# Two-layer adaLN-conditioned transformer trunk with feed-forward and mixed attention blocks

A Trainium2 kernel in Tile, and a series of changes to it. Each change is traced through the code, then its result is given.

Each layer runs a gated feed-forward, an attention block and a second feed-forward over 512 latent and, except in the last layer's second feed-forward, 256 context columns, kept transposed in `X`. The main matmuls on TensorE use split operands: `mm3` sums three products of high and low F32R parts in PSUM, and ScalarE and VectorE evacuate and split the results again. Weights stream by DMA through `rawp`, ScalarE and GpSimd split them into `w` tiles, and `W.get` finds a block by its place in `ORDER`. Generators interleave norms, weight conversion and the adaLN units of `Ada` with the matmuls. Most large tiles share 27 slots of the tag `T6`, given at first write in code order and returned after the last access.

## The inputs

The reference program's inputs, by name, type and shape:

~~~text
x: float32 [1, 512, 1024]
c: float32 [1, 1024]
ctx: float32 [1, 256, 1024]
c_ctx: float32 [1024]
w_ada: float32 [2, 1024, 9216]
b_ada: float32 [2, 9216]
ffn1_w1: float32 [2, 1024, 2816]
ffn1_w3: float32 [2, 1024, 2816]
ffn1_w2: float32 [2, 2816, 1024]
w_in: float32 [2, 1024, 2816]
w_out: float32 [2, 1024, 1024]
na_rpb: float32 [2, 4, 15, 31]
gm_ws: float32 [2, 4, 128, 128]
gm_bs: float32 [2, 4, 128]
gm_norm: float32 [2, 4, 64]
da_lq1: float32 [2, 64]
da_lk1: float32 [2, 64]
da_lq2: float32 [2, 64]
da_lk2: float32 [2, 64]
da_subln: float32 [2, 128]
ffn2_w1: float32 [2, 1024, 2816]
ffn2_w3: float32 [2, 1024, 2816]
ffn2_w2: float32 [2, 2816, 1024]
final_norm: float32 [1024]
~~~

## The kernel

This version passes the check below. Parts that the changes do not touch are left out, as marked.

~~~python
import math
from contextlib import ExitStack
import numpy as np
import concourse.bass as bass
import concourse.tile as tile
from concourse import mybir
from concourse._compat import with_exitstack
from concourse.masks import make_identity
F32 = mybir.dt.float32
F32R = mybir.dt.float32r
AF = mybir.ActivationFunctionType
ALU = mybir.AluOpType
AX = mybir.AxisListType
PSUM = bass.MemoryType.PSUM
DRAM = bass.MemoryType.DRAM
P = 128
D = 1024
NK = D // P
DFF = 2816
NF = DFF // P
LAT = 512
CTX = 256
TOK = LAT + CTX
DEPTH = 2
NH = 4
GRID = 64
EPS = 1e-6
NEG = -1e30
UB = 6
UW = UB * P
AW = 512
NADA = 9 * NK
LEAD = 2 * NK
OFF = {"qa": 0, "ka": 256, "va": 512, "ub": 768, "vb": 1024, "qd": 1280, "kd": 1792, "vd": 2304}
KC0 = [min(max(16 * j - 8, 0), GRID - 32) for j in range(4)]
CL = (0, LAT, 0)
CC = (LAT, CTX, 1)
CLA = (0, 256, 0)
CLB = (256, 256, 0)
GROUPS = [[0, 1]] + [list(range(a, a + 4)) for a in range(2, NF, 4)]
def ffn_steps():
    seq = [("up2", [0, 1])]
    nxt = 2
    for g in GROUPS:
        while nxt <= min(g[-1] + 1, NF - 1):
            seq.append(("up", [nxt]))
            nxt += 1
        seq.append(("down", g))
    return seq
def att_blocks(l):
# ... lines 51 to 55 left out
    def nat(name, i):
        return [("win", l, 0, k, c0[name] + 2 * i + j) for k in range(NK) for j in range(2)]
    def col(name, i):
        return [("win", l, 0, k, c0[name] + i) for k in range(NK)]
    seq += nat("vb", 0) + col("ub", 0) + col("ub", 1) + col("qa", 1) + col("ka", 1)
    for h in range(NH):
        if h % 2 == 0:
            seq += nat("vd", h // 2)
        seq += col("kd", h) + col("qd", h)
    for part in ((2, 3, 0, 1), range(4, NK)):
        for d in range(NK):
            seq += [("wout", l, 0, k, d) for k in part]
    return seq
def stream_order():
    order = []
    for l in range(DEPTH):
        for which in (1, 2):
            for kind, ffs in ffn_steps():
                if kind == "up2":
# ... lines 75 to 86 left out
ORDER = stream_order()
POS = {b: i for i, b in enumerate(ORDER)}
NU = -(-len(ORDER) // UB)
class Weights:
    def __init__(self, nc, big, rawp, src):
        self.nc, self.big, self.rawp, self.src = nc, big, rawp, src
        self.raw, self.tiles = {}, {}
        self.dma_at = self.conv_at = self.cur = 0
        self.ahead_by = 4
    def _dma(self, u):
        while self.dma_at <= min(u, NU - 1):
            t = self.rawp.tile([P, UW], F32, name="wraw", tag="raw")
            self.nc.sync.dma_start(out=t, in_=self.src[self.dma_at])
            self.raw[self.dma_at] = t
            self.dma_at += 1
    def _conv(self, u):
        nc = self.nc
        while self.conv_at <= min(u, NU - 1):
            self._dma(self.conv_at + 2)
            raw = self.raw.pop(self.conv_at)
            t = self.big.tile([P, 2, UW], F32R, name="w", tag="T6")
            nc.scalar.activation(t[:, 0], raw, AF.Copy)
            nc.gpsimd.tensor_tensor(t[:, 1], raw, t[:, 0].bitcast(F32), ALU.subtract)
            self.tiles[self.conv_at] = t
            self.conv_at += 1
    def ahead(self, limit=None):
        if self.conv_at <= self.cur + (self.ahead_by if limit is None else limit):
            self._conv(self.conv_at)
    def get(self, key, n=1):
        i = POS[key]
        u, o = divmod(i, UB)
        self.cur = max(self.cur, u)
        self._conv(u)
        t = self.tiles[u]
        return t[:, 0, o * P : (o + n) * P], t[:, 1, o * P : (o + n) * P]
@with_exitstack
def trunk(ctx: ExitStack, tc, a, out):
    nc = tc.nc
    big = ctx.enter_context(tc.tile_pool(name="big", bufs=27))
    rawp = ctx.enter_context(tc.tile_pool(name="rawp", bufs=5))
    tmpp = ctx.enter_context(tc.tile_pool(name="tmpp", bufs=6))
    accp = ctx.enter_context(tc.tile_pool(name="accp", bufs=2))
    cst = ctx.enter_context(tc.tile_pool(name="cst", bufs=1))
    sml = ctx.enter_context(tc.tile_pool(name="sml", bufs=4))
    psA = ctx.enter_context(tc.tile_pool(name="psA", bufs=2, space=PSUM))
    psB = ctx.enter_context(tc.tile_pool(name="psB", bufs=4, space=PSUM))
    drp = ctx.enter_context(tc.tile_pool(name="drp", bufs=1, space=DRAM))
    ctx.enter_context(tc.manual_schedule())
    def t6(shape, dt, name):
        return big.tile(shape, dt, name=name, tag="T6")
    def tmp(n, name="tmp"):
        return tmpp.tile([P, n], F32, name=name, tag="tmp")
    def bank(shape=(P, 512), name="bk"):
        return psB.tile(list(shape), F32, name=name, tag="B")
    def banks(name="bks"):
        return psA.tile([P, 2, 512], F32, name=name, tag="A")
    def small(n, name):
        return sml.tile([P, n], F32, name=name, tag=name)
    def f(ap):
        return ap.bitcast(F32)
    def touch(func):
        nc.scalar.activation(spare, ones[:, 0:1], func)
    def split(hi, lo, src, scale=None):
        if scale is None:
            nc.scalar.activation(hi, src, AF.Copy)
            nc.vector.tensor_tensor(lo, src, f(hi), ALU.subtract)
        else:
            nc.scalar.activation(hi, src, AF.Copy, scale=scale)
            nc.vector.scalar_tensor_tensor(lo, src, scale, f(hi), ALU.mult, ALU.subtract)
    def mm3(o, s, m, first, last):
        nc.tensor.matmul(o, s[0], m[0], start=first, stop=False)
        nc.tensor.matmul(o, s[0], m[1], start=False, stop=False)
        nc.tensor.matmul(o, s[1], m[0], start=False, stop=last)
    def pair(t, cols, rows=slice(None)):
        return t[rows, 0, cols], t[rows, 1, cols]
    ident = cst.tile([P, P], F32, name="ident")
    make_identity(nc, ident)
    ones = cst.tile([P, P], F32, name="ones")
    nc.vector.memset(ones, 1.0)
    spare = cst.tile([P, 1], F32, name="spare")
    mhalf = cst.tile([P, 24], F32, name="mhalf")
    nc.vector.memset(mhalf, -0.5)
    cT = cst.tile([P, NK, 2], F32, name="cT")
    cpad = tmp(NK * 32, "cpad").rearrange("p (k w) -> p k w", w=32)
    nc.vector.memset(cpad, 0.0)
    sel = cst.tile([P, 2], F32, name="sel")
    nc.vector.tensor_reduce(sel, ident.rearrange("p (j w) -> p w j", w=32)[:, 0:2], AX.X, ALU.add)
    cB = cst.tile([P, 2, 2, AW], F32, name="cB")
    part = cst.tile([P, NK, 4], F32, name="part")
    bada = cst.tile([P, DEPTH, 72], F32, name="bada")
    modT = [cst.tile([P, 72, 2], F32, name=f"modT{l}") for l in range(DEPTH)]
    s1 = [cst.tile([P, 3, NK, 2], F32, name=f"s1_{l}") for l in range(DEPTH)]
    gt = [cst.tile([P, 3, NK, 2], F32, name=f"gt_{l}") for l in range(DEPTH)]
    fin = cst.tile([P, NK], F32, name="fin")
    subg = cst.tile([P, DEPTH], F32, name="subg")
    lam = cst.tile([P, DEPTH], F32, name="lam")
    nc.sync.dma_start(out=cT, in_=a["cT"])
    nc.sync.dma_start(out=bada, in_=a["badaT"])
    class Ada:
        def __init__(self):
            self.units = [(l, n) for l in range(DEPTH) for n in range(NADA)][LEAD:]
            self.at = self.dma_at = 0
            self.raw = {}
            self.done = {(0, m) for m in range(2)}
        def fetch(self, u):
            while self.dma_at <= min(u, len(self.units) - 1):
                l, n = self.units[self.dma_at]
                t = t6([P, 3, AW], F32, "araw")
                nc.sync.dma_start(out=t[:, 0:2], in_=a["wadaT"][l, n])
                self.raw[self.dma_at] = t
                self.dma_at += 1
        def unit(self):
            if self.at >= len(self.units):
                return
            l, n = self.units[self.at]
            self.fetch(self.at)
            raw = self.raw.pop(self.at)
            self.at += 1
            for v in range(2):
                for h in range(2):
                    nc.vector.tensor_tensor_reduce(
                        out=raw[:, 2],
                        in0=raw[:, h],
                        in1=cB[:, v, h],
                        op0=ALU.mult,
# ... lines 212 to 224 left out
        def store(self, l, c0, n, src):
            nc.vector.tensor_tensor(
                modT[l][:, c0 : c0 + n, :],
                src.rearrange("p (c v) -> p c v", v=2),
                bada[:, l, c0 : c0 + n, None].to_broadcast([P, n, 2]),
                ALU.add,
            )
        def need(self, l, m):
            while (l, m) not in self.done:
                self.unit()
            self.derive(l, m, 0, NK)
        def derive(self, l, m, k0, n):
            src = modT[l][:, 8 * m + k0 : 8 * m + k0 + n, :]
            if m % 3 == 1:
                nc.vector.tensor_scalar(s1[l][:, m // 3, k0 : k0 + n], src, 1.0, None, ALU.add)
            elif m % 3 == 2:
                nc.vector.tensor_scalar(gt[l][:, m // 3, k0 : k0 + n], src, 1.0 if m == 5 else 0.5, None, ALU.mult)
    ada = Ada()
    W = Weights(nc, big, rawp, a["wst"])
    X = [None] * 4
    def xs(d, ch):
        return X[d // 2][:, d % 2, ch[0] : ch[0] + ch[1]]
    class Norm:
        def __init__(self, ch):
            self.ch = ch
            self.acc = accp.tile([P, ch[1]], F32, name="acc", tag="acc")
            self.n, self.sq = 0, None
        def add(self, src):
            n = self.ch[1]
            if self.n == 0:
                nc.scalar.activation(self.acc, src, AF.Square)
            else:
                sq = tmp(n, "sq")
                nc.scalar.activation(sq, src, AF.Square)
                self.push()
                self.sq = sq
            self.n += 1
        def push(self):
            if self.sq is not None:
                nc.vector.tensor_tensor(self.acc, self.acc, self.sq, ALU.add)
                self.sq = None
        def root(self, count):
            self.push()
            nt = self.ch[1] // P
            self.bc = ps = bank(name="bc")
            for t in range(nt):
                nc.tensor.matmul(ps[:, t : t + 1], self.acc[:, t * P : (t + 1) * P], ones[:, 0:1], start=True, stop=True)
            self.rs = rstd(ps[:, 0:nt], nt, count)
        def diag(self):
            self.dg = diag(self.rs, self.ch[1] // P)
        def spread(self):
            n = self.ch[1]
            nc.tensor.matmul(self.bc[:, 0:n], ones, self.dg[:, 0:n], start=True, stop=True)
            self.dg = None
    def rstd(src, n, count):
        ms = small(24, "ms")
        nc.vector.tensor_scalar(ms[:, 0:n], src, 1.0 / count, EPS, ALU.mult, ALU.add)
        rs = small(24, "rs")
        nc.gpsimd.tensor_tensor(rs[:, 0:n], ms[:, 0:n], mhalf[:, 0:n], ALU.pow)
        return rs
    def diag(rs, n, c0=0):
        dg = tmp(512, "dg")
        nc.vector.tensor_tensor(
            dg[:, 0 : n * P].rearrange("p (t q) -> p t q", q=P),
            ident[:, None, :].to_broadcast([P, n, P]),
            rs[:, c0 : c0 + n, None].to_broadcast([P, n, P]),
            ALU.mult,
        )
        return dg
    def norm_gen(nm, xn, l, sub, run=NK):
        c0, n, v = nm.ch
        nm.root(D)
        yield
        nm.diag()
        yield
        nm.spread()
        yield
        sh = [modT[l][:, 24 * sub + k, v : v + 1] for k in range(NK)]
        last = None
        def low(k, val):
            hi, lo = pair(xn[k], slice(c0, c0 + n))
            nc.vector.scalar_tensor_tensor(lo, val, sh[k], f(hi), ALU.add, ALU.subtract)
        for k in range(NK):
            val = tmp(n, "val")
            nc.vector.scalar_tensor_tensor(val, xs(k, nm.ch), s1[l][:, sub, k, v : v + 1], nm.bc[:, 0:n], ALU.mult, ALU.mult)
            nc.scalar.activation(xn[k][:, 0, c0 : c0 + n], val, AF.Identity, bias=sh[k])
            if last is not None:
                low(*last)
                yield
            last = (k, val)
            if k % run == run - 1:
                low(*last)
                last = None
                yield
    def drain(g):
        for _ in g:
            pass
    class Prep:
        def __init__(self, chs, l=None, sub=None):
            self.chs, self.l, self.sub = chs, l, sub
            if l is not None:
                ada.need(l, 3 * sub)
                ada.need(l, 3 * sub + 1)
                self.xn = new_xn()
            self.gens = []
        def start(self, nm):
            nm.push()
            self.gens.append(norm_gen(nm, self.xn, self.l, self.sub))
        def tick(self, seg, step):
            for c, g in enumerate(self.gens):
                n = 0
                if len(self.chs) > 2:
                    n = step in (1, 4, 6) if seg == c + 1 else seg == c + 2
                elif c == 0:
                    n = (0, 1, 0, 1, 1, 1, 1, 1)[step] if seg == 1 else 2
                elif seg == 2:
                    n = (0, 0, 0, 1, 1, 1, 4, 4)[step]
                for _ in range(n):
                    next(g, None)
        def finish(self, c):
            drain(self.gens[c])
    PACE, PACE0 = (0, 1, 1), (2, 1, 1)
    def up_tail(ps1, ps3, n, g, c0):
        s = tmp(n, "silu")
        nc.scalar.activation(s, ps1, AF.Silu)
        nc.vector.tensor_tensor(s, s, ps3, ALU.mult)
        hi, lo = pair(g, slice(c0, c0 + n))
        split(hi, lo, s)
    def up2_gen(l, which, ffs, ch, xn, G):
# ... lines 354 to 356 left out
        for k in range(NK):
            for i, ff in enumerate(ffs):
                for w in range(2):
                    mm3(
# ... lines 361 to 367 left out
            yield
        for i, ff in enumerate(ffs):
            up_tail(ps[i][:, 0, 0:n], ps[i][:, 1, 0:n], n, G[ff], c0)
        yield
    def up_gen(l, which, ff, ch, xn, G):
        c0, n, v = ch
        if n > 256:
            ps = banks("up")
        else:
            ps = bank((P, 2, 256), "upc")
        for w in range(2):
            for k in range(NK):
                mm3(
                    ps[:, w, 0:n],
                    W.get((("w1", "w3")[w], l, which, k, ff)),
                    pair(xn[k], slice(c0, c0 + n)),
                    k == 0,
                    k == NK - 1,
                )
                if k % 4 == 3:
                    W.ahead()
                    if w and k == NK - 1:
                        up_tail(ps[:, 0, 0:n], ps[:, 1, 0:n], n, G[ff], c0)
                    yield
    def gate_add(ps, l, sub, d, ch):
        x = xs(d, ch)
        nc.vector.scalar_tensor_tensor(x, ps, gt[l][:, sub, d, ch[2] : ch[2] + 1], x, ALU.mult, ALU.add)
    def down_gen(l, which, ffs, ch, G, nm):
        c0, n, v = ch
        sub = 0 if which == 1 else 2
        for d in range(NK):
            ps = bank(name="dn")
            for i, ff in enumerate(ffs):
                mm3(
                    ps[:, 0:n],
                    W.get(("w2", l, which, ff, d)),
                    pair(G[ff], slice(c0, c0 + n)),
                    i == 0,
                    i == len(ffs) - 1,
                )
            W.ahead()
            gate_add(ps[:, 0:n], l, sub, d, ch)
            if nm is not None:
                nm.add(xs(d, ch))
            yield
    def new_xn():
        return [t6([P, 2, TOK], F32R, "xn") for _ in range(NK)]
    def ffn(l, which, whole, prep, after, per, late=None):
        sub = 0 if which == 1 else 2
        G = {}
        W.ahead_by = 4
        xn, chs = prep.xn, prep.chs
        hooks = NF - 2 + len(GROUPS) - 1
        stop = min(ada.at + (6 if late else 0) + per[0] + (per[1] + per[2]) * hooks, len(ada.units)) - (1 if late else 0)
        def more(n):
            for _ in range(n):
                if ada.at < stop:
                    ada.unit()
            ada.fetch(min(ada.at + 1, stop - 1))
        for kind, ffs in ffn_steps():
            if kind == "up2":
                for ff in ffs:
                    G[ff] = t6([P, 2, TOK], F32R, "g")
                for c, ch in enumerate(chs):
                    seg = len(chs) + c
                    if c == 0 or late is not None:
                        for step, _ in enumerate(up2_gen(l, which, ffs, ch, xn, G)):
                            if step < NK:
                                prep.tick(seg, step)
                            if c and step % 2:
                                more(1)
                        if c == 0 and late is not None:
                            W.ahead_by = 1
                            G[2] = t6([P, 2, TOK], F32R, "g")
                            for step, _ in enumerate(up_gen(l, which, 2, ch, xn, G)):
                                prep.tick(0, step)
                                if step % 2 == 0:
                                    more(1)
                    else:
                        prep.finish(c)
                        for i, ff in enumerate(ffs):
                            for step, _ in enumerate(up_gen(l, which, ff, ch, xn, G)):
                                prep.tick(seg, 4 * i + step)
                prep.finish(len(chs) - 1)
                if late is not None:
                    late()
                    W.ahead_by = 4
                more(per[0])
            elif kind == "up":
                begun = ffs[0] in G
                if not begun:
                    G[ffs[0]] = t6([P, 2, TOK], F32R, "g")
                for ch in whole[1:] if begun else whole:
                    drain(up_gen(l, which, ffs[0], ch, xn, G))
                    more(per[1 if ch is CL else 2])
            elif ffs[-1] < NF - 1:
                if ffs[0] == 0:
                    ada.need(l, 3 * sub + 2)
                for ch in whole:
                    drain(down_gen(l, which, ffs, ch, G, None))
                    more(per[1 if ch is CL else 2])
                for ff in ffs:
                    del G[ff]
            else:
                xn.clear()
                nxt = after()
                for c, ch in enumerate(nxt.chs):
                    nm = Norm(ch)
                    for step, _ in enumerate(down_gen(l, which, ffs, ch, G, nm)):
                        nxt.tick(c, step)
                    nxt.start(nm)
                return nxt
    class Filler:
        def __init__(self):
            self.queue, self.timed, self.done = [], [], set()
            self.cur = None
            self.credit, self.ratio = 0.0, 1.0
        def add(self, tag, gen):
            self.queue.append((tag, gen))
        def step(self):
            for t in list(self.timed):
                t[0] -= 1
# ... lines 490 to 492 left out
            if self.cur is None:
                if not self.queue:
                    return None
                self.cur = self.queue.pop(0)
            cost = next(self.cur[1], None)
            if cost is None:
                self.done.add(self.cur[0])
# ... lines 500 to 502 left out
        def until(self, tag):
            while tag not in self.done:
                self.step()
        def spend(self, cost):
            self.credit += cost * self.ratio
            while self.credit > 0:
                c = self.step()
                if c is None:
                    return
                self.credit -= c
        def later(self, n, fn):
            self.timed.append([n, fn])
        def finish(self):
            while self.step() is not None or self.timed:
                pass
    def attention(l, prep, after):
# ... lines 519 to 522 left out
        xsave = drp.tile([4, P, 2, TOK], F32, name=f"xsave{l}")
        msave = drp.tile([4, P, 2, TOK], F32, name=f"msave{l}")
        vsave = drp.tile([LAT, 2, 256], F32, name=f"vsave{l}")
        qch = [CL, CC] if both else [CL]
        ncol = TOK if both else LAT
        F = Filler()
        def save(tile_, i):
            nc.sync.dma_start(out=msave[i, :, :, 0:ncol], in_=f(tile_[:, :, 0:ncol]))
        def cols(ch):
            return slice(ch[0], ch[0] + ch[1])
        def wkey(name, k, i=0):
            return ("win", l, 0, k, OFF[name] // P + i)
        def nat_mm(ps, tt, k, name, i):
            mm3(ps, pair(xn[k], slice(tt * P, (tt + 1) * P)), W.get(wkey(name, k, 2 * i), 2), k == 0, k == NK - 1)
        def col_mm(ps, ch, k, name, i):
            mm3(ps[:, 0 : ch[1]], W.get(wkey(name, k, i)), pair(xn[k], cols(ch)), k == 0, k == NK - 1)
        def nat_gen(name, i, tts, use):
            for tt in tts:
                ps = bank(name="nat")
                for k in range(NK):
                    nat_mm(ps[:, 0:256], tt, k, name, i)
                    if k == 4:
                        W.ahead()
                use(tt, ps[:, 0:256])
                yield 2620
        def col_gen(name, i, chs, use):
            for ch in chs:
                ps = bank(name="tp")
                for k in range(NK):
                    col_mm(ps, ch, k, name, i)
                    if k % 4 == 3:
                        W.ahead()
                        if ch is CL and k == 3:
                            yield 2590
                use(ch, ps[:, 0 : ch[1]])
                yield 2600
# ... lines 559 to 562 left out
        def va_use(tt, ps):
            dst = stage[tt // 2][:, tt % 2] if tt < 4 else vac[:, tt - 4]
            split(dst[:, 0], dst[:, 1], ps)
# ... lines 566 to 584 left out
        def qk_na(i):
            qa[i], ka[i] = t6([P, 2, TOK], F32R, "qa"), t6([P, 2, TOK], F32R, "ka")
            return qk_use(qa[i], 0.125), qk_use(ka[i], None)
# ... lines 588 to 630 left out
        class NaUnit:
            def __init__(self, th, j, ctxq):
                self.th, self.j, self.ctxq, self.o = th, j, ctxq, None
                self.cost = 1700 if ctxq else 3500
            def prefetch(self):
                if not self.ctxq:
                    self.bias = rawp.tile([P, 3, 256], F32, name="nbias", tag="raw")
                    nc.sync.dma_start(out=self.bias, in_=a["nab"][l, self.th, self.j])
# ... lines 639 to 681 left out
            def s0b(self):
                n = 256 if self.ctxq else 512
                rs = small(2, "nrs")
                nc.vector.reciprocal(rs, self.ss)
                for h in range(2):
                    nc.vector.tensor_scalar(self.p[h][:, 0:n], self.p[h][:, 0:n], rs[:, h : h + 1], None, ALU.mult)
            def s1(self):
                nk = 2 if self.ctxq else 4
                self.pt = [t6([P, 4, 256], F32R, "npt") for _ in range(2)]
                for k0 in range(0, nk, 2):
                    ps = bank((P, 2, 256), "nat")
                    for i in range(2):
                        for h in range(2):
                            nc.tensor.transpose(
                                ps[:, i, h * P : (h + 1) * P], self.p[h][:, (k0 + i) * P : (k0 + i + 1) * P], ident
                            )
                    split(self.pt[0][:, k0 : k0 + 2], self.pt[1][:, k0 : k0 + 2], ps)
                self.p = None
# ... lines 700 to 741 left out
        def vb_use(tt, ps):
            nc.scalar.activation(gv[:, tt], ps, AF.Gelu)
            sq = tmp(256, "gsq")
            nc.scalar.activation(sq, gv[:, tt], AF.Square)
            nc.vector.tensor_reduce(sums[:, 4 * tt : 4 * tt + 4], sq.rearrange("p (g w) -> p g w", w=64), AX.X, ALU.add)
        def ub_use(i):
            def use(ch, ps):
                nc.scalar.activation(gu[:, i, cols(ch)], ps, AF.Gelu)
            return use
        def qk1_gen():
            uq, uk = qk_na(1)
            yield from col_gen("qa", 1, qch, uq)
            yield from col_gen("ka", 1, [CL, CC], uk)
# ... lines 755 to 760 left out
        def load_windows():
            src = vsave.rearrange("(h r c) e d -> h r c (e d)", h=2, c=GRID)
            for j in range(4):
                for half in range(2):
                    i = 2 * j + half
                    for r in range(4):
                        nc.sync.dma_start(
                            out=f(vaw[i // 3][32 * r : 32 * r + 32, i % 3]).rearrange("p e d -> p (e d)"),
                            in_=src[half, r, KC0[j] : KC0[j] + 32],
                        )
# ... lines 771 to 813 left out
        def vd_gen(i):
            vd[i] = [t6([P, 3, 2, 256], F32R, "vd") for _ in range(2)]
            def use(tt, ps):
                dst = vd[i][tt // 3][:, tt % 3]
                split(dst[:, 0], dst[:, 1], ps)
            yield from nat_gen("vd", i, range(6), use)
# ... lines 820 to 833 left out
                def turn():
                    nc.gpsimd.tensor_tensor(sw, sw, rope[:, 1], ALU.mult)
                    nc.vector.tensor_tensor(r, r, rope[:, 0], ALU.mult)
                def add():
                    nc.vector.tensor_tensor(r, r, sw, ALU.add)
                    nc.scalar.activation(hi, r, AF.Copy)
                def low():
                    nc.vector.tensor_tensor(lo, r, f(hi), ALU.subtract)
                    store[h] = t
                    F.done.add(f"{name}{h}")
# ... lines 844 to 852 left out
        def shared_bank(name, of):
            box = {}
            def get(j):
                if of(j) not in box:
                    box[of(j)] = bank((P, 2, 256), name)
                return box[of(j)]
            return get
# ... lines 860 to 871 left out
        class DiffUnit:
            def __init__(self, h, qt, last):
                self.h, self.qt, self.last, self.ctxq = h, qt, last, qt >= 4
                self.n = 256 if self.ctxq else TOK
                self.cost = 1900 if self.ctxq else 3600
            def prefetch(self):
                pass
# ... lines 879 to 912 left out
            def s0b(self):
                n = self.n
                rs = small(2, "drs")
                nc.vector.reciprocal(rs, self.ss)
                e0, e1 = self.e[:, 0, 0:n], self.e[:, 1, 0:n]
                nc.vector.tensor_scalar(e1, e1, rs[:, 1:2], lam[:, l : l + 1], ALU.mult, ALU.mult)
                nc.vector.scalar_tensor_tensor(e0, e0, rs[:, 0:1], e1, ALU.mult, ALU.subtract)
# ... lines 920 to 936 left out
            def s2(self):
# ... lines 938 to 942 left out
                kts = [4, 5] if self.ctxq else list(range(6))
                for i, tt in enumerate(kts):
                    v = [vd[h // 2][tt // 3][:, tt % 3, e, (h % 2) * P : (h % 2) * P + P] for e in range(2)]
                    mm3(o[:, 0:256], v, (hi[:, i], lo[:, i]), i == 0, i == len(kts) - 1)
                c0 = (self.qt - 1) * P
                nc.scalar.activation(craw[h][:, c0 : c0 + 256], o[:, 0:256], AF.Copy)
                if self.last:
                    qd.pop(h)
                    kd.pop(h)
                    if h % 2:
                        vd.pop(h // 2)
                    tails.append(sub_norm(h))
        class Lazy(dict):
            def __missing__(self, i):
                self[i] = t6([P, 2, TOK], F32, "craw")
                return self[i]
        crt = Lazy()
        for h in range(NH):
            qts = ([4, 5] if both else []) + list(range(4))
            units += [DiffUnit(h, qt, qt == qts[-1]) for qt in qts]
        def sub_norm(h):
            src = craw.pop(h)
            m = t6([P, 2, TOK], F32R, "mixc")
            parts = [(0, 4)] + ([(4, 2)] if both else [])
            sqs = []
            for t0, n in parts:
                sqs.append(tmp(512, "ssq"))
                nc.scalar.activation(sqs[-1][:, 0 : n * P], src[:, t0 * P : (t0 + n) * P], AF.Square)
            yield
            st = bank(name="sst")
            for (t0, n), sq in zip(parts, sqs):
                for t in range(n):
                    nc.tensor.matmul(st[:, t0 + t : t0 + t + 1], sq[:, t * P : (t + 1) * P], ones[:, 0:1], start=True, stop=True)
            del sqs, sq
            nn = 6 if both else 4
            rs = rstd(st[:, 0:nn], nn, P)
            yield
            for t0, n in parts:
                dg = diag(rs, n, t0)
                yield
                bc = bank(name="sbc")
                nc.tensor.matmul(bc[:, 0 : n * P], ones, dg[:, 0 : n * P], start=True, stop=True)
                c = slice(t0 * P, (t0 + n) * P)
                val = tmp(512, "sval")
                nc.vector.scalar_tensor_tensor(
                    val[:, 0 : n * P], src[:, c], subg[:, l : l + 1], bc[:, 0 : n * P], ALU.mult, ALU.mult
                )
                nc.scalar.activation(m[:, 0, c], val[:, 0 : n * P], AF.Copy)
                yield
                nc.vector.tensor_tensor(m[:, 1, c], val[:, 0 : n * P], f(m[:, 0, c]), ALU.subtract)
                del val, dg
            if h % 2:
                del crt[h // 2]
            mixc[h] = m
        mixes = [None] * NK
        def reload(i, k):
            mixes[k] = t6([P, 2, TOK], F32R, "mix")
            nc.sync.dma_start(out=f(mixes[k][:, :, 0:ncol]), in_=msave[i, :, :, 0:ncol])
        def reload_mixes():
            reload(0, 2)
            reload(1, 3)
            yield 0.0
        def reload_x():
            for k in range(NK):
                xn[k] = None
            reload(2, 0)
            reload(3, 1)
            for d2 in range(4):
                X[d2] = t6([P, 2, TOK], F32, "x")
                nc.sync.dma_start(out=X[d2], in_=xsave[d2])
            ada.need(l, 5)
            yield 5000.0
        def out_tile(d, ch, part):
            c0, n, v = ch
            ps = bank(name="op")
            for i, k in enumerate(part):
                mm3(ps[:, 0:n], W.get(("wout", l, 0, k, d)), pair(mixes[k], slice(c0, c0 + n)), i == 0, i == len(part) - 1)
            W.ahead()
            gate_add(ps[:, 0:n], l, 1, d, ch)
        def out_gen():
            for d in range(NK):
                for ch in qch:
                    out_tile(d, ch, (2, 3, 0, 1))
                    yield 2600 if ch is CL else 1310
        F.queue.insert(len(F.queue) - 1, ("mixes", reload_mixes()))
        F.add("x", reload_x())
        F.add("outa", out_gen())
        tails = []
        N = len(units)
        fill = 104000.0 + (21000.0 if both else 0.0)
        F.ratio = 0.86 * fill / sum(u.cost for u in units)
        F.credit = 0.0
        for i in range(N + 2):
            if i + 1 < N:
                units[i + 1].prefetch()
            if i < N:
                units[i].s0()
            cost = units[min(i, N - 1)].cost
            F.spend(cost / 2)
            if 0 <= i - 2:
                units[i - 2].s2()
            F.spend(cost / 2)
            if i < N:
                units[i].s0b()
            if 0 <= i - 1 < N:
                units[i - 1].s1()
            for t in list(tails):
                if next(t, t) is t:
                    tails.remove(t)
        del vaw, vac
        while tails:
            F.step()
            for t in list(tails):
                if next(t, t) is t:
                    tails.remove(t)
        F.finish()
        del rope
        for h in range(NH):
            mixes[4 + h] = mixc[h]
        nxt = after()
        for c, ch in enumerate(nxt.chs):
            nm = Norm(ch)
            for d in range(NK):
                out_tile(d, ch, range(4, NK))
                nm.add(xs(d, ch))
                nxt.tick(c, d)
            nxt.start(nm)
# ... lines 1070 to 1072 left out
    for d2 in range(4):
        X[d2] = t6([P, 2, TOK], F32, "x")
        nc.sync.dma_start(out=X[d2][:, :, 0:LAT], in_=a["xT"][:, 2 * d2 : 2 * d2 + 2, 0:LAT])
    first, rows, lv = {}, {}, []
    def fetch_first(c):
        first[c] = [t6([P, 2, AW], F32, "ada0") for _ in range(4)]
        for i, t in enumerate(first[c]):
            nc.sync.dma_start(out=t, in_=a["wada"][c, 2 * i : 2 * i + 2].rearrange("k p n -> p k n"))
    def first_ada(c):
        ps = bank(name="ada0ps")
        for k in range(NK):
            j = k % 4
            nc.tensor.matmul(
                ps[32 * j : 32 * j + 32],
                cpad[:, k, :],
                first[c][k // 2][:, k % 2],
                start=k < 4,
                stop=k >= 4,
                tile_position=(0, 32 * j),
            )
        del first[c]
        row = tmp(AW, "adarow")
        nc.scalar.activation(row, ps, AF.Copy)
        rows[c] = row
    def first_map(c):
        row = rows.pop(c)
        ps = bank(name="ada0t")
        for i in range(4):
            nc.tensor.matmul(ps[:, 2 * i : 2 * i + 2], row[:, i * P : (i + 1) * P], sel, start=True, stop=True)
        for m in range(2):
            ada.store(0, 8 * m + 2 * c, 2, ps[:, 4 * m : 4 * m + 4])
        ada.derive(0, 1, 2 * c, 2)
    for c in range(3):
        fetch_first(c)
        W._dma(c)
    nL, nC = Norm(CL), Norm(CC)
    for d in range(NK):
        nL.add(xs(d, CL))
    nL.push()
    xn = new_xn()
    gL, gC = norm_gen(nL, xn, 0, 0, 2), norm_gen(nC, xn, 0, 0)
    def begin():
        next(gL)
        next(gL)
        next(gL)
        first_ada(0)
        W.ahead()
        fetch_first(3)
        W._dma(3)
        for d2 in range(4):
            nc.sync.dma_start(out=X[d2][:, :, LAT:TOK], in_=a["xT"][:, 2 * d2 : 2 * d2 + 2, LAT:TOK])
        W._dma(4)
        nc.sync.dma_start(out=cB, in_=a["cB"])
        both_lv = rawp.tile([P, DEPTH, 256], F32, name="lv", tag="raw")
        for l in range(DEPTH):
            lv.append(both_lv[:, l])
            nc.sync.dma_start(out=lv[l], in_=a["lamv"][l])
        nc.sync.dma_start(out=fin, in_=a["finT"])
        nc.sync.dma_start(out=subg, in_=a["subg"])
        first_map(0)
        next(gL)
        next(gL)
        first_ada(1)
        yield
        for c in range(1, 4):
            first_map(c)
            next(gL)
            next(gL)
            yield
            if c < 3:
                first_ada(c + 1)
                yield
        for d in range(0, NK, 4):
            for e in range(d, d + 4):
                nC.add(xs(e, CC))
            yield
        nC.push()
        nc.scalar.activation(cB, cB, AF.Silu)
        yield
        yield from gC
    class First(Prep):
        def __init__(self):
            super().__init__([CL, CC])
            self.xn = xn
            self.g = begin()
            next(self.g)
        def tick(self, seg, step):
            for _ in range((1, 1, 1, 4)[step] if seg == 0 else 1):
                next(self.g, None)
        def finish(self, c):
            drain(self.g)
    def lambdas():
        for l in range(DEPTH):
            init = 0.8 - 0.6 * math.exp(-0.3 * l)
            dots = small(2, "dots")
            for i in range(2):
                pr = tmp(64, "lpr")
                nc.vector.tensor_tensor(
                    pr, lv[l][:, 128 * i : 128 * i + 64], lv[l][:, 128 * i + 64 : 128 * i + 128], ALU.mult
                )
                nc.vector.tensor_reduce(dots[:, i : i + 1], pr, AX.X, ALU.add)
            nc.scalar.activation(dots, dots, AF.Exp)
            nc.vector.scalar_tensor_tensor(lam[:, l : l + 1], dots[:, 0:1], init, dots[:, 1:2], ALU.add, ALU.subtract)
            nc.vector.tensor_scalar(subg[:, l : l + 1], subg[:, l : l + 1], 1.0 - init, None, ALU.mult)
        lv.clear()
    class Last(Prep):
        def start(self, nm):
            nm.push()
            self.gens.append(self.tail(nm))
        def tail(self, nm):
            c0, n, v = nm.ch
            nm.root(D)
            yield
            nm.diag()
            yield
            nm.spread()
            yield
            for d in range(NK):
                o = tmp(n, "o")
                nc.vector.scalar_tensor_tensor(o, xs(d, nm.ch), fin[:, d : d + 1], nm.bc[:, 0:n], ALU.mult, ALU.mult)
                nc.sync.dma_start(out=out[d * P : (d + 1) * P, c0 : c0 + n], in_=o)
                yield
    full, thirds, halves = [CL, CC], [CLA, CLB, CC], [CLA, CLB]
    prep = First()
    for l in range(DEPTH):
        last = l == DEPTH - 1
        prep = ffn(l, 1, full, prep, lambda: Prep(thirds, l, 1), *((PACE,) if l else (PACE0, lambdas)))
        prep = attention(l, prep, lambda: Prep(halves if last else thirds, l, 2))
        if last:
            prep = ffn(l, 2, [CL], prep, lambda: Last(halves), (0, 0, 0))
            for c in range(2):
                prep.finish(c)
        else:
            prep = ffn(l, 2, full, prep, lambda: Prep(thirds, l + 1, 0), PACE)
def _pack(i):
    f32 = np.float32
# ... lines 1209 to 1213 left out
    wst = np.zeros((NU, P, UB, P), f32)
    for n, (kind, l, which, r, c) in enumerate(ORDER):
        m = i["w_in"] if kind == "win" else i["w_out"] if kind == "wout" else w[kind][which]
        wst[n // UB, :, n % UB] = m[l, r * P : (r + 1) * P, c * P : (c + 1) * P]
    tokens = np.concatenate([i["x"][0], i["ctx"][0]], 0)
    xT = tokens.T.reshape(NK, P, TOK).transpose(1, 0, 2)
    cT = np.stack([i["c"][0], i["c_ctx"]], -1).reshape(NK, P, 2).transpose(1, 0, 2)
    lead = np.concatenate([np.r_[256 * c : 256 * c + 256, D + 256 * c : D + 256 * c + 256] for c in range(4)])
    wada = i["w_ada"][0][:, lead].reshape(NK, P, 4, AW).transpose(2, 0, 1, 3)
    wadaT = i["w_ada"].transpose(0, 2, 1).reshape(DEPTH, NADA, P, 2, AW)
    cB = np.broadcast_to(np.stack([i["c"][0], i["c_ctx"]]).reshape(1, 2, 2, AW), (P, 2, 2, AW))
    rows, kh = LAT // GRID, 8
    nab = np.zeros((DEPTH, 2, 4, P, 3, kh * 32), f32)
    r = np.arange(rows)
    dr = np.arange(kh)[None, :] - r[:, None] + 7
# ... lines 1229 to 1241 left out
    rope = np.stack([np.tile(cos, (4, 1)), np.concatenate([-sin, sin, -sin, sin], 0)], 1).astype(f32)
# ... lines 1243 to 1264 left out
def kernel(**inputs):
# ... lines 1266 to 1269 left out
    aps = {
        k: nc.dram_tensor(f"in_{k}_dram", v.shape, mybir.dt.from_np(v.dtype), kind="ExternalInput").ap()
        for k, v in arrays.items()
    }
    out = nc.dram_tensor("out_dram", (D, LAT), F32, kind="ExternalOutput").ap()
# ... lines 1275 to 1280 left out
~~~

## The check

Each version is built for the chip and then run in the instruction-level simulator with its race detector on. The run must end, and the outputs must be finite and agree with the reference within bounds. A version can fail by a data race (a PSUM bank conflict among them), a semaphore race, a deadlock, NaN or inf, wrong values, a read of memory that it has not written, or a refusal by the build. The simulator fills memory that was never written with NaN and refuses most reads of bytes that still belong to an earlier tile. Tile gives a tile its slot at its first write; tiles of one tag take their slots in the order in which the code first writes them, while other ready work may be reordered; a deadlock over slots is found when the kernel is built.

## Change 1, to the kernel above

~~~diff
--- before.py
+++ after.py
@@ -62,7 +62,7 @@
         if h % 2 == 0:
             seq += nat("vd", h // 2)
         seq += col("kd", h) + col("qd", h)
-    for part in ((2, 3, 0, 1), range(4, NK)):
+    for part in (range(0, 4), range(4, NK)):
         for d in range(NK):
             seq += [("wout", l, 0, k, d) for k in part]
     return seq
@@ -270,12 +270,8 @@
             for t in range(nt):
                 nc.tensor.matmul(ps[:, t : t + 1], self.acc[:, t * P : (t + 1) * P], ones[:, 0:1], start=True, stop=True)
             self.rs = rstd(ps[:, 0:nt], nt, count)
-        def diag(self):
-            self.dg = diag(self.rs, self.ch[1] // P)
         def spread(self):
-            n = self.ch[1]
-            nc.tensor.matmul(self.bc[:, 0:n], ones, self.dg[:, 0:n], start=True, stop=True)
-            self.dg = None
+            spread(self.rs, self.ch[1] // P, self.bc)
     def rstd(src, n, count):
         ms = small(24, "ms")
         nc.vector.tensor_scalar(ms[:, 0:n], src, 1.0 / count, EPS, ALU.mult, ALU.add)
@@ -291,11 +287,13 @@
             ALU.mult,
         )
         return dg
+    def spread(rs, n, ps):
+        dg = diag(rs, n)
+        nc.tensor.matmul(ps[:, 0 : n * P], ones, dg[:, 0 : n * P], start=True, stop=True)
+        return ps
     def norm_gen(nm, xn, l, sub, run=NK):
         c0, n, v = nm.ch
         nm.root(D)
-        yield
-        nm.diag()
         yield
         nm.spread()
         yield
@@ -334,11 +332,11 @@
             for c, g in enumerate(self.gens):
                 n = 0
                 if len(self.chs) > 2:
-                    n = step in (1, 4, 6) if seg == c + 1 else seg == c + 2
+                    n = step in (1, 6) if seg == c + 1 else seg == c + 2
                 elif c == 0:
-                    n = (0, 1, 0, 1, 1, 1, 1, 1)[step] if seg == 1 else 2
+                    n = (0, 1, 0, 0, 1, 1, 1, 1)[step] if seg == 1 else 2
                 elif seg == 2:
-                    n = (0, 0, 0, 1, 1, 1, 4, 4)[step]
+                    n = (0, 0, 0, 1, 0, 1, 4, 4)[step]
                 for _ in range(n):
                     next(g, None)
         def finish(self, c):
@@ -418,7 +416,7 @@
         W.ahead_by = 4
         xn, chs = prep.xn, prep.chs
         hooks = NF - 2 + len(GROUPS) - 1
-        stop = min(ada.at + (6 if late else 0) + per[0] + (per[1] + per[2]) * hooks, len(ada.units)) - (1 if late else 0)
+        stop = min(ada.at + (4 if late else 0) + per[0] + (per[1] + per[2]) * hooks, len(ada.units))
         def more(n):
             for _ in range(n):
                 if ada.at < stop:
@@ -437,7 +435,6 @@
                             if c and step % 2:
                                 more(1)
                         if c == 0 and late is not None:
-                            W.ahead_by = 1
                             G[2] = t6([P, 2, TOK], F32R, "g")
                             for step, _ in enumerate(up_gen(l, which, 2, ch, xn, G)):
                                 prep.tick(0, step)
@@ -995,18 +992,14 @@
                 del crt[h // 2]
             mixc[h] = m
         mixes = [None] * NK
-        def reload(i, k):
-            mixes[k] = t6([P, 2, TOK], F32R, "mix")
-            nc.sync.dma_start(out=f(mixes[k][:, :, 0:ncol]), in_=msave[i, :, :, 0:ncol])
         def reload_mixes():
-            reload(0, 2)
-            reload(1, 3)
+            for i, k in ((0, 2), (1, 3), (2, 0), (3, 1)):
+                mixes[k] = t6([P, 2, TOK], F32R, "mix")
+                nc.sync.dma_start(out=f(mixes[k][:, :, 0:ncol]), in_=msave[i, :, :, 0:ncol])
             yield 0.0
         def reload_x():
             for k in range(NK):
                 xn[k] = None
-            reload(2, 0)
-            reload(3, 1)
             for d2 in range(4):
                 X[d2] = t6([P, 2, TOK], F32, "x")
                 nc.sync.dma_start(out=X[d2], in_=xsave[d2])
@@ -1022,7 +1015,7 @@
         def out_gen():
             for d in range(NK):
                 for ch in qch:
-                    out_tile(d, ch, (2, 3, 0, 1))
+                    out_tile(d, ch, range(0, 4))
                     yield 2600 if ch is CL else 1310
         F.queue.insert(len(F.queue) - 1, ("mixes", reload_mixes()))
         F.add("x", reload_x())
@@ -1114,7 +1107,6 @@
     def begin():
         next(gL)
         next(gL)
-        next(gL)
         first_ada(0)
         W.ahead()
         fetch_first(3)
@@ -1123,9 +1115,8 @@
             nc.sync.dma_start(out=X[d2][:, :, LAT:TOK], in_=a["xT"][:, 2 * d2 : 2 * d2 + 2, LAT:TOK])
         W._dma(4)
         nc.sync.dma_start(out=cB, in_=a["cB"])
-        both_lv = rawp.tile([P, DEPTH, 256], F32, name="lv", tag="raw")
         for l in range(DEPTH):
-            lv.append(both_lv[:, l])
+            lv.append(tmp(256, "lv"))
             nc.sync.dma_start(out=lv[l], in_=a["lamv"][l])
         nc.sync.dma_start(out=fin, in_=a["finT"])
         nc.sync.dma_start(out=subg, in_=a["subg"])
@@ -1157,7 +1148,7 @@
             self.g = begin()
             next(self.g)
         def tick(self, seg, step):
-            for _ in range((1, 1, 1, 4)[step] if seg == 0 else 1):
+            for _ in range((1, 0, 1, 4)[step] if seg == 0 else 1):
                 next(self.g, None)
         def finish(self, c):
             drain(self.g)
@@ -1182,8 +1173,6 @@
         def tail(self, nm):
             c0, n, v = nm.ch
             nm.root(D)
-            yield
-            nm.diag()
             yield
             nm.spread()
             yield
~~~

This change merges `diag` into `spread`, retunes tick counts, drops `W.ahead_by = 1`, reorders `wout`, reloads all four mixes together, moves `lv` to `tmp`, and changes `stop`. Two things are to be checked: whether the tiles of `T6` and `tmp` live at each first write fit their slots, and whether the retuned ticks write every `xn` block before `up2_gen` or `up_gen` reads it.

When CL's `up2_gen` has ended, `T6` holds four `x`, eight `xn`, `G[0]` and `G[1]`. Its 32 weight blocks and the 16 of `up_gen` for `ff` 2 fill units 0 to 7, and CC reads all eight again. `ahead_by` stays 4, so with `cur` at 7 conversion reaches unit 11: twelve `w`.

`more(1)` at step 0 fetches adaLN indices 0 to 2. At step 2 it consumes index 1 and fetches index 3. Live then are 4 + 8 + 2 + 12 tiles and index 2, which is 27 of 27. Index 2 is reduced only in CC's `up2_gen`, behind VectorE's subtraction into `G[2]`, whose first write follows index 3's. CC's matmuls, which would free weights, need `xn` activations placed behind ScalarE's copy into `G[2]`. The circle closes on the `araw` tile.

Up to here `tmp` peaks at five of six: `cpad`, two `lv`, two `val`. The ticks hold too: `begin` has 18 yields left, and 8 + 6 + 4 ticks spend them by CC's step 3. The build cannot place the `araw` fetch.

Verdict: it deadlocks.

Result: the version deadlocked.

~~~text
DeadlockException: Deadlock detected!
Tile araw_577 (needed by I-578, InstDMACopy from kernel.py::195) is waiting for a slot of tag 'T6' of pool 'big' (bufs=27); all of that tag's slots are held by araw_534, g_260, g_261, w_207, w_277, w_308, w_336, w_369, w_397, w_430, w_456, w_485, w_516, w_550, w_567, x_114, x_116, x_118, x_120, xn_176, xn_177, xn_178, xn_179, xn_180, xn_181, xn_182, xn_183.
If the tiles on a line above must be live at the same time, raise bufs= for their tag or give some of them another tag.
  line 1264, in kernel: with tile.TileContext(nc) as tc:
~~~

## Change 2, to the kernel above

This one passes the check and is taken as given; some later changes start from it.

~~~diff
--- before.py
+++ after.py
@@ -418,7 +418,7 @@
         W.ahead_by = 4
         xn, chs = prep.xn, prep.chs
         hooks = NF - 2 + len(GROUPS) - 1
-        stop = min(ada.at + (6 if late else 0) + per[0] + (per[1] + per[2]) * hooks, len(ada.units)) - (1 if late else 0)
+        stop = min(ada.at + (6 if late else 0) + per[0] + (per[1] + per[2]) * hooks, len(ada.units))
         def more(n):
             for _ in range(n):
                 if ada.at < stop:
~~~

## Change 3, on top of change 2

~~~diff
--- before.py
+++ after.py
@@ -161,8 +161,10 @@
         return t[rows, 0, cols], t[rows, 1, cols]
     ident = cst.tile([P, P], F32, name="ident")
     make_identity(nc, ident)
-    ones = cst.tile([P, P], F32, name="ones")
+    ones = cst.tile([P, 1], F32, name="ones")
     nc.vector.memset(ones, 1.0)
+    onesr = cst.tile([P, P], F32R, name="onesr")
+    nc.vector.tensor_copy(onesr, ones.to_broadcast([P, P]))
     spare = cst.tile([P, 1], F32, name="spare")
     mhalf = cst.tile([P, 24], F32, name="mhalf")
     nc.vector.memset(mhalf, -0.5)
@@ -273,8 +275,7 @@
         def diag(self):
             self.dg = diag(self.rs, self.ch[1] // P)
         def spread(self):
-            n = self.ch[1]
-            nc.tensor.matmul(self.bc[:, 0:n], ones, self.dg[:, 0:n], start=True, stop=True)
+            spread(self.bc, self.dg)
             self.dg = None
     def rstd(src, n, count):
         ms = small(24, "ms")
@@ -283,14 +284,25 @@
         nc.gpsimd.tensor_tensor(rs[:, 0:n], ms[:, 0:n], mhalf[:, 0:n], ALU.pow)
         return rs
     def diag(rs, n, c0=0):
-        dg = tmp(512, "dg")
-        nc.vector.tensor_tensor(
-            dg[:, 0 : n * P].rearrange("p (t q) -> p t q", q=P),
-            ident[:, None, :].to_broadcast([P, n, P]),
-            rs[:, c0 : c0 + n, None].to_broadcast([P, n, P]),
-            ALU.mult,
-        )
-        return dg
+        two = sml.tile([P, 2, 4], F32R, name="two", tag="two")
+        nc.vector.tensor_copy(two[:, 0, 0:n], rs[:, c0 : c0 + n])
+        nc.vector.tensor_tensor(two[:, 1, 0:n], rs[:, c0 : c0 + n], f(two[:, 0, 0:n]), ALU.subtract)
+        dgs = []
+        for t in range(0, n, 2):
+            dg = tmpp.tile([P, 2, 2, P], F32R, name="dg", tag="tmp")
+            nc.vector.tensor_tensor(
+                dg,
+                ident[:, None, None, :].to_broadcast([P, 2, 2, P]),
+                f(two[:, :, t : t + 2, None]).to_broadcast([P, 2, 2, P]),
+                ALU.mult,
+            )
+            dgs.append(dg)
+        return dgs
+    def spread(ps, dgs):
+        for t, dg in enumerate(dgs):
+            for e in range(2):
+                o = ps[:, 256 * t : 256 * t + 256]
+                nc.tensor.matmul(o, onesr, dg[:, e].rearrange("p t q -> p (t q)"), start=e == 0, stop=e == 1)
     def norm_gen(nm, xn, l, sub, run=NK):
         c0, n, v = nm.ch
         nm.root(D)
@@ -418,7 +430,7 @@
         W.ahead_by = 4
         xn, chs = prep.xn, prep.chs
         hooks = NF - 2 + len(GROUPS) - 1
-        stop = min(ada.at + (6 if late else 0) + per[0] + (per[1] + per[2]) * hooks, len(ada.units))
+        stop = min(ada.at + (4 if late else 0) + per[0] + (per[1] + per[2]) * hooks, len(ada.units))
         def more(n):
             for _ in range(n):
                 if ada.at < stop:
@@ -437,7 +449,6 @@
                             if c and step % 2:
                                 more(1)
                         if c == 0 and late is not None:
-                            W.ahead_by = 1
                             G[2] = t6([P, 2, TOK], F32R, "g")
                             for step, _ in enumerate(up_gen(l, which, 2, ch, xn, G)):
                                 prep.tick(0, step)
@@ -981,7 +992,7 @@
                 dg = diag(rs, n, t0)
                 yield
                 bc = bank(name="sbc")
-                nc.tensor.matmul(bc[:, 0 : n * P], ones, dg[:, 0 : n * P], start=True, stop=True)
+                spread(bc, dg)
                 c = slice(t0 * P, (t0 + n) * P)
                 val = tmp(512, "sval")
                 nc.vector.scalar_tensor_tensor(
~~~

This change spreads the norm factors through two-part F32R diagonals and `onesr`, shrinks `ones` to one column, lowers the `late` allowance in `stop`, and drops `W.ahead_by = 1`. Two things are to be checked: whether `T6` has slots for weights converted four units ahead during the early `up_gen`, and whether the `dg` tiles fit `tmp` and their matmuls reproduce the factor in every column.

The early `up_gen` on `ff` 2 starts with four `x`, eight `xn`, `G[0]` and `G[1]` in `T6`. Together with `up2_gen` it reads 48 weight blocks, units 0 to 7, and CC must read every one again. Without `W.ahead_by = 1` the allowance is four: at step 2 `cur` is 7 and conversion goes to unit 11. That makes 4 + 8 + 2 + 12 = 26.

`more(1)` at step 0 fetched adaLN indices 1 and 2 after reducing 0. At step 2 it reduces 1 and fetches 3, with 2 still held: 27 slots taken, a 28th wanted. The lower `stop`, 56, does not bind this early. Index 2 is reduced after VectorE's part of the `split` into `G[2]`, and `G[2]` gets its slot only after index 3. CC's `xn` activations also follow ScalarE's copy into `G[2]`, so the weights stay held.

For `dg`, `nL` makes two beside `cpad`, three of six slots. Each column sums a high and a low diagonal entry, started at `e == 0` and stopped at `e == 1`, so the factor is whole. The `araw` fetch deadlocks.

Verdict: it deadlocks.

Result: the version deadlocked.

~~~text
DeadlockException: Deadlock detected!
Tile araw_590 (needed by I-591, InstDMACopy from kernel.py::197) is waiting for a slot of tag 'T6' of pool 'big' (bufs=27); all of that tag's slots are held by araw_543, g_269, g_270, w_217, w_286, w_317, w_345, w_378, w_406, w_439, w_465, w_494, w_525, w_559, w_581, x_116, x_118, x_120, x_122, xn_178, xn_179, xn_180, xn_181, xn_182, xn_183, xn_184, xn_185.
If the tiles on a line above must be live at the same time, raise bufs= for their tag or give some of them another tag.
  line 1286, in kernel: with tile.TileContext(nc) as tc:
~~~

## Change 4, to the kernel above

~~~diff
--- before.py
+++ after.py
@@ -448,10 +448,8 @@
                         for i, ff in enumerate(ffs):
                             for step, _ in enumerate(up_gen(l, which, ff, ch, xn, G)):
                                 prep.tick(seg, 4 * i + step)
-                prep.finish(len(chs) - 1)
                 if late is not None:
                     late()
-                    W.ahead_by = 4
                 more(per[0])
             elif kind == "up":
                 begun = ffs[0] in G
~~~

This change removes `prep.finish(len(chs) - 1)` after the `up2` step and the line that sets `W.ahead_by` back to 4 after `late()`. Two things are to be checked: whether the remaining ticks and `finish` calls write every block of `xn` before a matmul reads it, and whether weight conversion with `W.ahead_by` left at 1 still gives each `W.get` its tile without a slot deadlock.

`begin` has 19 yields left after `First.__init__`: five in the loop over `c`, two around `nC.add`, one after the `Silu`, and eleven in `gC`. CL's `up2_gen` ticks eight times and the early `up_gen` 1 + 1 + 1 + 4 = 7. So seven of `gC`'s eleven are spent and `xn[0]` to `xn[3]` are written for CC before its step 0. Each CC step ticks once more: `xn[4]` is written after step 0, and the nineteenth tick, after step 3, writes `xn[7]`. In every other `ffn` call `late` is None, and `prep.finish(c)` runs for each `c` from 1 to the last before `up_gen` reads. The removed call always met an exhausted generator.

`get` calls `_conv(u)` itself, so a tile exists for any allowance. With 1 in place of 4, conversion never runs further ahead at any line, so the live `w` tiles are a subset and `T6` is no fuller. `_dma(self.conv_at + 2)` is relative to conversion: two raw tiles wait between conversions, whatever the allowance. The next `ffn` sets 4 again.

Verdict: it passes the check.

Result: the version passed the check.

## Change 5, on top of change 2

~~~diff
--- before.py
+++ after.py
@@ -62,7 +62,7 @@
         if h % 2 == 0:
             seq += nat("vd", h // 2)
         seq += col("kd", h) + col("qd", h)
-    for part in ((2, 3, 0, 1), range(4, NK)):
+    for part in (range(0, 4), range(4, NK)):
         for d in range(NK):
             seq += [("wout", l, 0, k, d) for k in part]
     return seq
@@ -437,7 +437,6 @@
                             if c and step % 2:
                                 more(1)
                         if c == 0 and late is not None:
-                            W.ahead_by = 1
                             G[2] = t6([P, 2, TOK], F32R, "g")
                             for step, _ in enumerate(up_gen(l, which, 2, ch, xn, G)):
                                 prep.tick(0, step)
@@ -448,10 +447,8 @@
                         for i, ff in enumerate(ffs):
                             for step, _ in enumerate(up_gen(l, which, ff, ch, xn, G)):
                                 prep.tick(seg, 4 * i + step)
-                prep.finish(len(chs) - 1)
                 if late is not None:
                     late()
-                    W.ahead_by = 4
                 more(per[0])
             elif kind == "up":
                 begun = ffs[0] in G
@@ -995,18 +992,14 @@
                 del crt[h // 2]
             mixc[h] = m
         mixes = [None] * NK
-        def reload(i, k):
-            mixes[k] = t6([P, 2, TOK], F32R, "mix")
-            nc.sync.dma_start(out=f(mixes[k][:, :, 0:ncol]), in_=msave[i, :, :, 0:ncol])
         def reload_mixes():
-            reload(0, 2)
-            reload(1, 3)
+            for i, k in ((0, 2), (1, 3), (2, 0), (3, 1)):
+                mixes[k] = t6([P, 2, TOK], F32R, "mix")
+                nc.sync.dma_start(out=f(mixes[k][:, :, 0:ncol]), in_=msave[i, :, :, 0:ncol])
             yield 0.0
         def reload_x():
             for k in range(NK):
                 xn[k] = None
-            reload(2, 0)
-            reload(3, 1)
             for d2 in range(4):
                 X[d2] = t6([P, 2, TOK], F32, "x")
                 nc.sync.dma_start(out=X[d2], in_=xsave[d2])
@@ -1022,7 +1015,7 @@
         def out_gen():
             for d in range(NK):
                 for ch in qch:
-                    out_tile(d, ch, (2, 3, 0, 1))
+                    out_tile(d, ch, range(0, 4))
                     yield 2600 if ch is CL else 1310
         F.queue.insert(len(F.queue) - 1, ("mixes", reload_mixes()))
         F.add("x", reload_x())
~~~

This change reorders `wout` to `range(0, 4)`, reloads all four saved mixes in `reload_mixes`, and removes `W.ahead_by = 1`, its reset and `prep.finish`. Two things are to be checked: whether `T6` holds the four `mix` tiles with everything else live in attention, including any fetched `araw`, and whether it holds the weights converted ahead during the early `up_gen`.

`stop` is 58, while the `more` calls number 2 + 4 + 2 + 49 = 57, since `up` for 2 is begun and skips CL. Index 57 is fetched and stays in `T6` through the first attention. There `reload_mixes` now writes four `mix` tiles, not two, before the last queued generator, with `xn` still live. That is two slots more than in the version it starts from, beside an idle `araw`, but all of it is traced after the first `ffn`.

In that `ffn`, the early `up_gen` begins with four `x`, eight `xn`, `G[0]` and `G[1]`. Units 0 to 7 cover its 48 blocks so far, and CC reads them all again. With `ahead_by` 4 and `cur` 7 at step 2, conversion reaches unit 11: twelve `w`. adaLN index 2, fetched at step 0, is the 27th tile.

`more(1)` at step 2 then fetches index 3. Index 2's reductions stand behind VectorE's write of `G[2]`, CC's `xn` activations behind ScalarE's, and `G[2]` takes a slot only after index 3. No slot returns, so the build stops here first.

Verdict: it deadlocks.

Result: the version deadlocked.

~~~text
DeadlockException: Deadlock detected!
Tile araw_576 (needed by I-577, InstDMACopy from kernel.py::195) is waiting for a slot of tag 'T6' of pool 'big' (bufs=27); all of that tag's slots are held by araw_533, g_259, g_260, w_207, w_276, w_307, w_335, w_368, w_396, w_429, w_455, w_484, w_515, w_549, w_568, x_114, x_116, x_118, x_120, xn_176, xn_177, xn_178, xn_179, xn_180, xn_181, xn_182, xn_183.
If the tiles on a line above must be live at the same time, raise bufs= for their tag or give some of them another tag.
  line 1268, in kernel: with tile.TileContext(nc) as tc:
~~~

## Change 6, to the kernel above

~~~diff
--- before.py
+++ after.py
@@ -1022,7 +1022,7 @@
         def out_gen():
             for d in range(NK):
                 for ch in qch:
-                    out_tile(d, ch, (2, 3, 0, 1))
+                    out_tile(d, ch, range(0, 4))
                     yield 2600 if ch is CL else 1310
         F.queue.insert(len(F.queue) - 1, ("mixes", reload_mixes()))
         F.add("x", reload_x())
@@ -1123,9 +1123,8 @@
             nc.sync.dma_start(out=X[d2][:, :, LAT:TOK], in_=a["xT"][:, 2 * d2 : 2 * d2 + 2, LAT:TOK])
         W._dma(4)
         nc.sync.dma_start(out=cB, in_=a["cB"])
-        both_lv = rawp.tile([P, DEPTH, 256], F32, name="lv", tag="raw")
         for l in range(DEPTH):
-            lv.append(both_lv[:, l])
+            lv.append(tmp(256, "lv"))
             nc.sync.dma_start(out=lv[l], in_=a["lamv"][l])
         nc.sync.dma_start(out=fin, in_=a["finT"])
         nc.sync.dma_start(out=subg, in_=a["subg"])
~~~

This change makes `out_gen` accumulate `wout` blocks in the order 0 to 3, leaving `att_blocks` as it was, and takes the `lv` tiles from `tmp` instead of `rawp`. Two things are to be checked: whether `W.get` returns live, correct weight tiles when blocks are read out of stream order, and whether `tmp` has slots while both `lv` tiles stay live until `lambdas`.

`out_tile` uses the same `k` for `("wout", l, 0, k, d)` and `mixes[k]`, and `get` finds the block through `POS`, converting all units up to its own. `start` follows `i == 0`, so the four products still form one group, and `reload_x`, queued before `out_gen`, has loaded `mixes[0]` and `mixes[1]`. The four blocks of one `d` are consecutive and touch at most two units. A unit's slot returns only after its last reader, so a late read finds it live. In layer 0 CL and CC both read all four blocks, so both units live together in either order. In layer 1 `W.ahead` still runs after all four reads, with the same `cur`, so only a conversion inside `get` could find one extra unit live, and `reload_x` has by then exchanged eight `xn` for two `mix` and four `x`, two tiles fewer.

`tmp` has six slots. Until `first_ada(3)` the live tiles are `cpad`, two `lv` and either one `adarow` or two `val`: five at most, since `first_map` reads the row before the next `val`. Afterwards two `lv` stand beside at most two other tiles, such as `sq` or `val`: four. `lambdas` adds only `pr`.

Verdict: it passes the check.

Result: the version passed the check.
